# A change to a kernel

A Trainium2 kernel in raw Bass. Each change is traced through the code before it is run; then its result is given, and at the end why.

## The inputs

From the reference program:

~~~python
D_MODEL = 1024
BATCH = 1
SEQ = 256
DEPTH = 1
CHUNK = 64
N_MIXERS = 3
PLE_DIM = 256
D_FF = 4 * D_MODEL
NORM_EPS = 1e-6
SSM_GROUP = 16
SSM_GROUPS = D_MODEL // SSM_GROUP
SSM_STATE = 64
DT_MIN = 1e-3
DT_MAX = 1e-1
CONV_WIDTH = 3
FOX_HEAD_DIM = 64
FOX_HEADS = D_MODEL // FOX_HEAD_DIM
Q_BLOCK = 128
N_SSM_LAYERS = len(range(0, DEPTH, N_MIXERS))
N_CONV_LAYERS = len(range(1, DEPTH, N_MIXERS))
N_FOX_LAYERS = len(range(2, DEPTH, N_MIXERS))
DEPTH_2 = 2
GRID_W = 64
CTX_LEN = 256
HEAD_DIM = 64
BRANCH_WIDTH = D_MODEL // 2
FOURIER_GROUP_DIM = 64
FOURIER_GROUPS = BRANCH_WIDTH // FOURIER_GROUP_DIM
CONV_WIDTH_2 = BRANCH_WIDTH
CONV_KERNEL = 31
GQA_Q_HEADS = BRANCH_WIDTH // HEAD_DIM
GQA_GROUP = 4
GQA_KV_HEADS = GQA_Q_HEADS // GQA_GROUP
DIFF_QK_DIM = HEAD_DIM
DIFF_V_DIM = 2 * HEAD_DIM
DIFF_HEADS = BRANCH_WIDTH // DIFF_V_DIM
N_BRANCH = 4
FFN_HIDDEN = -(-8 * D_MODEL // (3 * 256)) * 256
ROPE_BASE = 10000.0
AXIS_ROT_DIM = HEAD_DIM // 2
EPS = 1e-6
def setup_inputs(seed=0):
    out = dict(first_inputs(seed))
    for name, value in second_inputs(seed + 1).items():
        if name != "x":
            out[name + "_2"] = value
    return out
def setup_inputs(seed=0):
    import zlib
    import numpy as np
    out = dict(_drawn_inputs(seed))
    spreads = {}
    factors = {'norm_ple': 8.0,
     'ssm_lam_re': 8.0,
     'ssm_lam_im': 2.874,
     'ssm_log_dt': 2.889,
     'ssm_b_re': 3.976,
     'ssm_b_im': 3.963,
     'ssm_c_re': 4.088,
     'ssm_c_im': 3.996,
     'norm_mix_2': 8.0,
     'conv_b_2': 8.0,
     'conv_ln_g_2': 8.0,
     'conv_ln_b_2': 8.0,
     'q_norm_2': 8.0,
     'k_norm_2': 8.0,
     'lam_q1_2': 4.267,
     'lam_k1_2': 3.067,
     'lam_q2_2': 3.862,
     'lam_k2_2': 5.504,
     'diff_norm_2': 8.0,
     'norm_ffn_2': 6.947,
     'final_norm_2': 2.908}
    for name, (base, spread) in spreads.items():
        noise = np.random.default_rng([zlib.crc32(name.encode()), seed]).standard_normal(out[name].shape)
        drawn = base * np.exp(spread * noise) if base else spread * noise
        out[name] = __import__('jax').numpy.asarray(drawn.astype(out[name].dtype))
    for name, factor in factors.items():
        out[name] = (out[name] * factor).astype(out[name].dtype)
    return out
~~~

## The kernel

This version passes the check below. Parts that the changes do not touch are left out, as marked.

~~~python
from contextlib import ExitStack
import numpy as np
import concourse.bass as bass
from concourse import mybir
F32 = mybir.dt.float32
F32R = mybir.dt.float32r
I32 = mybir.dt.int32
ALU = mybir.AluOpType
ACT = mybir.ActivationFunctionType
AX_X = mybir.AxisListType.X
P = 128
D = 1024
KD = D // P
SEQ = 256
CTX = 256
# ... lines 16 to 18 left out
GROUPS, GH, STATE = 64, 16, 64
CH = 8
NCH = SEQ // CH
PAIRS = GROUPS // 2
LAYERS = 2
BW = 512
TAPS = 31
# ... lines 26 to 30 left out
V_NMIX2, V_NFFN2, V_FIN2, V_CB, V_LG, V_LB, V_C, V_CC, V_DN = 384, 400, 416, 424, 432, 440, 448, 456, 464
C_ID, C_DFT, C_DIM, C_ROPE, C_EYE, C_SEL, C_END = 0, 128, 640, 896, 1024, 1040, 1072
C_REP, C_CHK, C_ALL = 1072, 1200, 1216
REP, CHK = 128, 256
# ... lines 35 to 61 left out
        self.eng, self.sem, self.n = eng, sem, 0
    def add(self, ins):
        ins.then_inc(self.sem, 1)
        self.n += 1
        return ins
    def value(self):
        return self.n
    def wait(self):
        self.eng.wait_ge(self.sem, self.value())
# ... lines 71 to 75 left out
def build(nc, A, out, spill):
    ctx = ExitStack()
    with ctx:
        base = [nc.sbuf_base]
        def at(name, shape, dt=F32, offset=None):
# ... lines 81 to 89 left out
        def sb(name, shape, dt=F32):
            return at(name, shape, dt)[0]
        def sem(name):
            return ctx.enter_context(nc.semaphore(name))
        const = sb("const", [P, C_END])
        ones = sb("ones", [P, P])
        vecs = sb("vecs", [P, 480])
# ... lines 97 to 104 left out
        xh = sb("xh", [P, KD, SEQ + CTX], F32R)
        xl = sb("xl", [P, KD, SEQ + CTX], F32R)
# ... lines 107 to 110 left out
        ident = const[:, C_ID:C_ID + P]
        gb = ctx.enter_context(nc.psum_tensor("gb", [P, 4, 512], F32))
        mb = ctx.enter_context(nc.psum_tensor("mb", [P, 4, 512], F32))
# ... lines 114 to 128 left out
        F = part_b("F", [P, 2, 8, 2, CH, GH])
        V = part_b("V", [P, NCH, 2, PAIRS])
        w1 = part_b("w1", [P, 4, 2, P])
# ... lines 132 to 134 left out
        gl = at("gl", [P, KD, 512], F32, offset=arena0)[0][:, :, 256:512].rearrange("p (s k) t -> p s k t", s=2)
        part_c = area(arena0 + 32768 + 8192, arena0 + 32768 + 16384)
        aP = part_c("aP", [P, CH + 1, 2, PAIRS])
        sq = part_c("sq", [P, D])
        tE = sq
        ss = part_c("ss", [P, 4, 2])
        chk = part_c("chk", [P, 2, GH])
        fac = part_c("fac", [P, NCH])
        sine = part_c("sine", [P, 1])
        part_w = area(arena0 + 32768 + 16384, arena0 + 65536)
        Bb = part_w("Bb", [P, 2, PAIRS, GH])
        Ct = part_w("Ct", [P, 2, PAIRS, 2 * GH])
        pw = part_w("pw", [P, CH + 1, 2, PAIRS])
        aS = part_w("aS", [P, 2, 2, PAIRS])
        part_d = area(arena1, end)
        E = part_d("E", [P, PAIRS, 2, CH, GH])
        toep_at = part_d.mark[0]
        toep = part_d("toep", [P, CH, GROUPS, GH])
        Fg = [F[:, 0], F[:, 1], F2, E[:, 24:32]]
# ... lines 154 to 158 left out
        U = part_d("U", [P, GROUPS, NCH])
        gain = at("gain", [P, PAIRS, GH], F32, offset=u_at)[0]
        s_at = part_d.mark[0]
        S = part_d("S", [P, NCH, 2, PAIRS])
        Bn = at("Bn", [P, 2, PAIRS, GH], F32, offset=s_at)[0]
        zeros = at("zeros", [P, GROUPS, GH], F32, offset=s_at + 4096)[0]
        Db = x[0:GH, 0:4, SEQ:SEQ + 256].rearrange("p k (g h) -> p k g h", h=GH)
        Dg = x[0:GH, 4:8, SEQ:SEQ + 256].rearrange("p k (g h) -> p k g h", h=GH)
        KT = at("KT", [P, 4, 2, 256], F32, offset=arena0)[0]
        part_d.mark[0] = (end - 3008) // 32 * 32
        sc = part_d("sc", [P, KD, 62])
# ... lines 170 to 248 left out
        s_small = sem("selectors_loaded")
        s_tab = sem("tables_loaded")
        s_pw = sem("powers_ready")
        s_aP = sem("chunk_powers_ready")
# ... lines 253 to 260 left out
        s_vc = sem("vectors_copied")
        s_Ctc = sem("c_copied")
        s_lc = sem("lambda_copied")
        s_th = sem("silu_tanh_ready")
        s_chk = sem("rstd_by_chunk_ready")
        s_fp5 = sem("factors_multiplied")
        s_fac = sem("factors_copied")
        s_F0 = sem("F_row_zero_copied")
        s_h32 = [sem(f"x_by_chunk_loaded{j}") for j in range(CH // 2)]
# ... lines 270 to 272 left out
        s_ac = sem("ada_group_copied")
# ... lines 274 to 286 left out
        s_sc = sem("silu_c_ready")
        s_F = sem("F_ready")
        s_w1t = sem("F_transposed")
        s_w1 = sem("w1_copied")
        s_w1u = sem("w1_used")
        s_E = sem("E_ready")
        s_ss = sem("squares_summed")
        s_U = sem("U_transposed")
        s_Uc = sem("U_copied")
        s_Vc = sem("V_copied")
        s_sk = sem("skip_ready")
        s_S = sem("states_ready")
        s_K = sem("K_multiplied")
        s_Kc = sem("K_copied")
        s_KT = sem("K_transposed_multiplied")
        s_KTc = sem("K_transposed_copied")
        s_yv = sem("Y_transposed_to_features")
        s_T = sem("toeplitz_placed")
        s_T0 = sem("toeplitz_zeroed")
        s_Y = sem("Y_multiplied")
        s_y2 = sem("y_squared")
        s_yw = sem("gelu_argument")
        s_yt = sem("gelu_tanh")
        s_yg = sem("gelu_ready")
        s_xh = sem("operand_hi")
        s_xl = sem("operand_lo")
# ... lines 313 to 382 left out
        s_vz = sem("vectors_cleared")
# ... lines 384 to 396 left out
        glu = A["ssm_w_glu"][0]
# ... lines 398 to 404 left out
        p_glu = phase("glu", 8, 4, lambda it, j: cols(glu, it * 512 + (j // 2) * 256 + (0 if j % 2 else D)),
# ... lines 406 to 462 left out
        GROUPS_ADA = ((0, 12), (12, 24), (24, 40), (40, 48))
        FIRST_ADA = GROUPS_ADA[0][1]
# ... lines 465 to 486 left out
        def home(n, T):
            o = HOME.get(n, 0) if T == SEQ else 0
            return slice(o, o + T)
# ... lines 490 to 497 left out
            r = rawv(p.g[it * p.body + j] % RING, p.kts[j], p.cols)
            return r[:, :, h * P:h * P + P] if p.cols == 256 else r[:, h * kt:(h + 1) * kt, :]
        def split_half(t, p, j, h):
            kt, n = half_shape(p, j)
# ... lines 502 to 508 stand in the diff
        def load(sp, g):
            if g == 0:
                sp.wait_ge(s_U, 1)
            if g >= RING:
                last = RINGSEQ[g - RING]
                if last[0] == "ada":
                    sp.wait_ge(ada_used, last[1] + 1)
                else:
                    sp.wait_ge(w_ready, 2 * (last[1].m0 + last[2] + 1))
            now = RINGSEQ[g]
            if now[0] == "ada":
                l, b = divmod(now[1], ADA)
                sp.dma_start(rawv(g % RING, KD), cols(wada[l], b * 256)).then_inc(landed[g % RING], 16)
            else:
                p, (it, j) = now[1], divmod(now[2], now[1].body)
                if in_two(g):
                    for e, src in enumerate(p.halves(it, j)):
                        sp.dma_start(rawv(g % RING, p.kts[j], p.cols)[64 * e:64 * e + 64], src)\
# ... lines 527 to 537 stand in the diff
        for g in range(len(RINGSEQ)):
            landed_by.append((landed_by[g - RING] if g >= RING else 0) + (32 if in_two(g) else 16))
        def ring_landed(eng, g):
            eng.wait_ge(landed[g % RING], landed_by[g])
        def has_landed(eng, p, it, j):
            ring_landed(eng, p.g[it * p.body + j])
        ada_acc = [gb[:, 3, 0:256], mb[:, 2, 0:256], mb[:, 3, 0:256], mb[:, 2, 0:256]]
        ada_out = [gb[:, 3, 256:320], mb[:, 2, 256:320], mb[:, 3, 256:320], mb[:, 2, 320:384]]
        def ada_block(pe, n):
            i, (n0, n1) = next((i, g) for i, g in enumerate(GROUPS_ADA) if g[0] <= n < g[1])
            ring_landed(pe, ada_g[n])
            if n == n0 and i == 3:
                pe.wait_ge(s_mod, 2)
            W, b, o = rawv(ada_g[n] % RING, KD), n - n0, ada_acc[i]
            for k in range(KD):
                c = 32 * (k % 4)
                ins = nc.tensor.matmul(o[c:c + 32, :], sc[:, k, 30 - 2 * b:62 - 2 * b], W[:, k, :],
                                       start=(b == 0 and k < 4), stop=(n == n1 - 1 and k >= 4))
            ins.then_inc(ada_used, 1)
        def ada_copy(act, i):
            act.wait_ge(ada_used, GROUPS_ADA[i][1])
            act.wait_ge(s_at, i)
            nc.scalar.copy(adat[:, :], ada_acc[i]).then_inc(s_ac, 1)
        def ada_select(pe, i):
            pe.wait_ge(s_ac, i + 1)
            for b in range(2):
# ... lines 564 to 569 stand in the diff
            a, h = FINAL[n]
            eng.wait_ge(s_on2, n + 1)
            hs = slice(512 * h, 512 * h + 512)
            eng.dma_start(out[0, a * P:(a + 1) * P, hs], onat[:, a, hs]).then_inc(s_out, 16)
        @block.sync
        def _(sp):
            sp.dma_start(const[:, 0:C_DFT], A["consts"][:, 0:C_DFT]).then_inc(s_const, 16)
# ... lines 577 to 585 left out
            sp.dma_start(lnat[:, 0, :], A["ssm_lam_re"][0].rearrange("(q g) p -> q (g p)", g=2)).then_inc(s_lnat, 16)
            sp.wait_ge(s_lnat, 16 * 3)
            xc = A["x"][0].rearrange("(c j) d -> j c d", j=CH)
            for ri, name in enumerate(("ssm_b_re", "ssm_b_im")):
                bn = A[name][0].rearrange("(q g) p h -> (g p) q h", g=2)
                for r in range(2):
                    sp.dma_start(Bn[:, ri, 16 * r:16 * r + 16, :], bn[:, 16 * r:16 * r + 16, :]).then_inc(s_Bn, 16)
            rowg = A["norm_mix"][0].rearrange("(q g h) -> g q h", g=2, h=GH)
            for g in range(2):
                sp.dma_start(gain[64 * g:64 * g + 64, :, :], rowg[g].partition_broadcast(64)).then_inc(s_Bn, 16)
            for j in range(CH):
                sp.dma_start(h32[:, CH - 1 - j, :], xc[j]).then_inc(s_h32[j // 2], 16)
            sp.dma_start(xnat[:, :, :], A["x"][0].rearrange("(a p) d -> p a d", p=P)).then_inc(s_xnat, 16)
            c_im = A["ssm_c_im"][0].rearrange("(r q g) h p -> r g q h p", r=4, g=2)
            for r in range(4):
                for g in range(2):
                    sp.dma_start(cnat[:, 1, r, 64 * g:64 * g + 64], c_im[r, g]).then_inc(s_gn, 16)
            sp.dma_start(const[:, C_EYE:C_END], A["consts"][:, C_EYE:C_END]).then_inc(s_small, 16)
            sp.dma_start(const[:, REP:CHK + GH], A["consts"][:, C_REP:C_ALL]).then_inc(s_small, 16)
            sp.wait_ge(s_vz, 1)
            nd = 0
            for r, n, k in vec:
                sp.dma_start(vnat[r:r + k, 0, :], rows(n)).then_inc(s_vnat, 16)
# ... lines 609 to 614 left out
            for n, k in vec3:
                sp.dma_start(vnat[r:r + k, 3, :], rows(n)).then_inc(s_vnat, 16)
# ... lines 617 to 619 left out
            sp.wait_ge(s_vz, 4)
            sp.wait_ge(s_ss, 1)
            sp.wait_ge(s_ct5, 1)
            for j in range(CH - 1):
                low = GH * (CH - 1 - j)
                sp.dma_start(toep[0:low, j, :, :], zeros[0:low, :, :]).then_inc(s_T0, 16)
            for g in range(len(RINGSEQ)):
# ... lines 627 to 634 stand in the diff
                        sp.wait_ge(s_xf, l + 1)
                        sp.dma_start(spill[:, :, 0:layer_T(l)], here).then_inc(s_xs, 16)
                    if g == L2[l]["b", 3].g[6]:
                        sp.wait_ge(s_xs, 16 * (l + 1))
                        sp.wait_ge(s_ott, l + 1)
                        sp.dma_start(here, spill[:, :, 0:layer_T(l)]).then_inc(s_xd, 16)
                load(sp, g)
            for n in range(1, len(FINAL), 2):
                final_store(sp, n)
            sp.wait_ge(s_out, 16 * 4)
        def unit_view(p, j, T):
            return gb[:, 2 * unit(p, j)[0], 0:T]
# ... lines 647 to 652 left out
        def wait_drained(eng, p, it, j, more=0):
# ... lines 654 to 665 left out
        def split_hi(act, g, h):
            p, it, j = g
            m = p.m0 + it * p.body + j
            has_landed(act, p, it, j)
            if m >= 2:
                act.wait_ge(mm_done, 2 * (m - 2) + h + 1)
            nc.scalar.copy(split_half(wh, p, j, h), raw_half(p, it, j, h)).then_inc(hi_ready, 1)
# ... lines 673 to 682 left out
        def gemm_act(act, p, evac, before=None, tail=None, split_first=True):
# ... lines 684 to 813 left out
        def rsqrt(T1, ms, y, t, ib, total, scale, eps, wide=None):
            def step(ins):
                T1.add(ins)
                T1.wait()
# ... lines 818 to 831 left out
            def step(ins):
                T1.add(ins)
                T1.wait()
# ... lines 835 to 895 left out
        def squares(T1, ring, f, nf, ts, more=None):
# ... lines 897 to 902 left out
            dst = ring[:, a, ts] if f < 2 else ring[:, f % 2:f % 2 + nf, ts]
# ... lines 904 to 917 left out
        def operand_act(act, n, ring, shift=None):
            _, T, _ = NORMS[n]
            for k in range(KD):
# ... lines 921 to 923 left out
                else:
                    for i, part in enumerate(parts(T)):
                        dst = xh[:, k, home(n, T) if T == SEQ else part]
# ... lines 927 to 929 left out
        def norm_dve(dve, T1, n, gain, ring, dg, shift=None):
# ... lines 931 to 935 left out
            for k in range(KD + 1):
# ... lines 937 to 943 left out
                if k:
                    dve.wait_ge(s_xh, op0[n] + k)
                    for i, part in enumerate(parts(T)):
                        here = home(n, T) if T == SEQ else part
# ... lines 948 to 1335 left out
        def branch4(pe, l, b, before=None):
# ... lines 1337 to 1386 left out
        def transposes_dve(dve, l, kind, i0, i1):
            for i in range(i0, i1):
                src, hi, lo, w, ntk, scale = tlist(l, kind)[i]
# ... lines 1390 to 1400 left out
        def ffn2_pe(pe, p, T, pairs, after=None):
# ... lines 1402 to 1564 left out
            def step(ins):
                D1.add(ins)
                D1.wait()
# ... lines 1568 to 1592 left out
        def layer_dve(dve, D1, l):
# ... lines 1594 to 1599 left out
            def step(ins):
                D1.add(ins)
                D1.wait()
# ... lines 1603 to 1676 left out
            def grouped_heads():
                all_drained(dve, q["gq"])
                here = gq if ns == 2 else mb
                yield from head_norm(here, BW, nt, qkg[:, l, 0, :], tmpg, squared=ns == 1)
                yield from rotate(here, BW, tmpg, into=None if ns == 2 else gq)
            def tap_steps():
                for k in range(TAPS):
                    for f in range(4):
# ... lines 1685 to 1690 left out
                        else:
# ... lines 1692 to 1694 left out
                            src, dst = m if k > FROM_PSUM else a, m if FROM_PSUM <= k < TAPS - 1 else a
# ... lines 1696 to 1700 left out
            FROM_PSUM = (TAPS_FIRST + TAPS_ZF + TAPS_EARLY + TAPS_DFT + 3 * TAPS_0) // 4
# ... lines 1702 to 1753 left out
            def branch_dve(b, between=None):
                p = q["b", b]
                for it in range(2):
                    for j in range(0, 4, 2):
# ... lines 1758 to 1764 left out
                        dst = mix[:, 2 * pair:2 * pair + 2, 0:T]
# ... lines 1766 to 1868 left out
            for half in range(2):
                for i in range(1 + half):
                    p, f0 = q["f1", half, i], ffn_pair0(l, half, i)
                    t0 = 4 * 2 * i if half else 0
                    for it in range(p.n // p.body):
                        for j in range(0, p.body, 2):
# ... lines 1875 to 1882 left out
                            dve.sem_inc(drained[unit(p, j + 1)[0]], 1)
                            dve.sem_inc(s_fp, 1)
                            dve.wait_ge(s_fh, pair + 1)
                            t = t0 + 4 * it + j
                            v.scalar_tensor_tensor(fhl[:, t:t + 2, home("layer", T)], two(pr2, s_, T), 0.5,
                                                   fhh[:, t:t + 2, home("layer", T)].bitcast(F32),
                                                   ALU.mult, ALU.subtract).then_inc(s_fl, 1)
# ... lines 1890 to 1892 left out
            dve.sem_inc(s_res, 1)
# ... lines 1894 to 1902 left out
        def _(act):
            A1 = Tally(act, s_act)
# ... lines 1905 to 1909 left out
            nc.scalar.copy(sm[:, 0:3, :], mb[:, 1, 0:96].rearrange("p (a q) -> p a q", a=3)).then_inc(s_lc, 1)
            act.wait_ge(s_lc, 1)
            A1.add(nc.scalar.activation(sm[:, 3, :], sm[:, 2, :], ACT.Exp))
            A1.wait()
            act.sem_inc(s_dt, 1)
            act.wait_ge(s_mag, 1)
            A1.add(nc.scalar.activation(sm[:, 6, :], sm[:, 4, :], ACT.Exp))
            A1.wait()
# ... lines 1918 to 1921 left out
            A1.wait()
            act.sem_inc(s_sin, 1)
            for j in range(CH):
                if j % 2 == 0:
                    act.wait_ge(s_h32[j // 2], 32)
                nc.scalar.copy(xg[:, :, CH - 1 - j, :], h32[:, CH - 1 - j, :].rearrange("p (g h) -> p g h", h=GH))\
                    .then_inc(s_xg, 1)
            act.wait_ge(s_xnat, 16)
            for a in range(2):
                if a:
                    A1.wait()
                A1.add(nc.scalar.activation(w1[:, :, :, :].rearrange("p a r m -> p (a r m)"), xnat[:, a, :], ACT.Square,
                                            accum_out=ss[:, 0, a:a + 1]))
            A1.wait()
# ... lines 1936 to 1941 stand in the diff
                    act.wait_ge(s_U, 1)
                if r == 2:
# ... lines 1944 to 2011 stand in the diff
            act.dma_start(pnat[:, :, :], A["p"][0, 0].rearrange("(a p) d -> p a d", p=P)).then_inc(s_p, 16)
            operand_act(act, 0, sqr)
            def relu(it, j):
                multiplied(act, p_m1, it, j)
                nc.scalar.activation(two(th, j % 2, SEQ), gview(p_m1, j, SEQ), ACT.Relu)\
                    .then_inc(drained[unit(p_m1, j)[0]], 1)
                act.wait_ge(s_r, 4 * it + (j + 1))
                nc.scalar.copy(hidh[:, slice(it * 8 + 2 * j, it * 8 + 2 * j + 2), :], two(pr, j % 2, SEQ)).then_inc(s_rq, 1)
            gemm_act(act, p_m1, relu)
            ada_copy(act, 1)
            gemm_act(act, p_m2, lambda it, j: None, tail=lambda: squares_act(act, 1, sqr), split_first=False)
            act.wait_ge(s_pn, 1)
            nc.scalar.copy(pth[:, :, :], gb[:, 3, :].rearrange("p (k t) -> p k t", k=2)).then_inc(s_ph, 1)
# ... lines 2025 to 2049 left out
        def _(pool):
            nc.gpsimd.memset(vnat[:, :, :], 0.0).then_inc(s_vz, 1)
            nc.gpsimd.memset(ones[:, :], 1.0).then_inc(s_ones, 1)
            nc.gpsimd.memset(sc[:, :, :], 0.0).then_inc(s_vz, 1)
            nc.gpsimd.memset(Ct[:, :, :, GH:], 0.0).then_inc(s_vz, 1)
            nc.gpsimd.memset(zeros[:, :, :], 0.0).then_inc(s_vz, 1)
# ... lines 2056 to 2071 left out
            for n, lo in ((1, 2), (2, 3), (4, 5)):
# ... lines 2073 to 2076 left out
                tmp = sm[:, 20:20 + n, :]
# ... lines 2078 to 2084 left out
            def e_half(r, ri):
                q = slice(8 * r, 8 * r + 8)
                shape = [P, 8, CH, GH]
                pj = [pw[:, 1:CH + 1, k, q].rearrange("p j q -> p q j").unsqueeze(3).to_broadcast(shape) for k in range(2)]
                lw = [Ct[:, k, q, 0:GH].unsqueeze(2).to_broadcast(shape) for k in range(2)]
                tmp = tE[:, :].rearrange("p (q j h) -> p q j h", q=8, h=GH)
                dst = E[:, 8 * r:8 * r + 8, ri, :, :]
                P1.add(g_.tensor_tensor(dst, pj[0], lw[ri], ALU.mult))
                pstep(g_.tensor_tensor(tmp, pj[1], lw[1 - ri], ALU.mult))
                pstep(g_.tensor_tensor(dst, dst, tmp, (ALU.add, ALU.subtract)[ri]))
# ... lines 2095 to 2194 left out
        def _(pe):
# ... lines 2196 to 2201 left out
            nc.tensor.transpose(mb[:, 1, 64:96], lnat[:, 2, :], ident[0:PAIRS, 0:PAIRS]).then_inc(s_lt, 1)
# ... lines 2203 to 2208 left out
            for k in range(KD):
                for a in range(2):
                    ins = nc.tensor.transpose(gb[:, k // 2, (k % 2) * 256 + a * P:(k % 2) * 256 + a * P + P],
                                              xnat[:, a, k * P:k * P + P], ident)
            ins.then_inc(s_xt, 1)
            pe.wait_ge(s_lc, 1)
            pe.wait_ge(s_xg, CH)
            for g in range(GROUPS):
                ins = nc.tensor.transpose(mb[:, g // 16, (g % 16) * NCH:(g % 16) * NCH + NCH],
# ... lines 2218 to 2334 stand in the diff
                        pe.wait_ge(s_xl, 8 * n + k + 1)
                return need
            def selection(group, at):
                return lambda i: ada_select(pe, group) if i == at else None
            gemm_pe(pe, p_glu, SEQ, X2("glu", SEQ), operand(0), selection(0, 0))
            norm_pe(pe, 0, sqr, diag, lambda: ada_block(pe, ada_tail["glu"][3]))
# ... lines 2341 to 2387 left out
        def _(dve):
            D1 = Tally(dve, s_dve)
            v = nc.vector
            def step(ins):
                D1.add(ins)
                D1.wait()
# ... lines 2394 to 2401 left out
            v.tensor_copy(lnat[:, 2, :].rearrange("p (g s) -> p g s", g=2),
                          lnat[:, 3, 0:2].unsqueeze(2).to_broadcast([PAIRS, 2, STATE])).then_inc(s_ldt, 1)
# ... lines 2404 to 2419 left out
            dve.sem_inc(s_ang, 1)
# ... lines 2421 to 2434 left out
            dve.sem_inc(s_pw, 1)
# ... lines 2436 to 2446 left out
            step(v.tensor_tensor(sm[:, 17, :], sm[:, 17, :], sm[:, 18, :], ALU.subtract))
            D1.add(v.tensor_tensor(sm[:, 15, :], sm[:, 15, :], sm[:, 19, :], ALU.mult))
            step(v.tensor_tensor(sm[:, 17, :], sm[:, 17, :], sm[:, 19, :], ALU.mult))
            dve.wait_ge(s_Bn, 16 * 6)
            cf = [sm[:, k, :].unsqueeze(2).to_broadcast([P, PAIRS, GH]) for k in (15, 17)]
            cmul(Bb[:, 0, :, :], Bb[:, 1, :, :], Bn[:, 0, :, :], Bn[:, 1, :, :], cf[0], cf[1],
                 tE[:, 0:PAIRS * GH].rearrange("p (q h) -> p q h", h=GH))
# ... lines 2454 to 2459 stand in the diff
            for a in range(2):
# ... lines 2461 to 2478 stand in the diff
                if r == 3:
                    dve.wait_ge(s_U, 1)
                J = CH - 1
                pv = gb[:, 0, 0:16 * J].rearrange("p (r j q) -> p r j q", r=2, j=J)
                for ri in range(2):
                    D1.add(v.tensor_copy(pv[:, ri], pw[:, 1:CH, ri, 8 * r:8 * r + 8]))
                D1.wait()
                for ri, op in ((0, ALU.subtract), (1, ALU.add)):
                    for q0, q1 in ((0, 3), (3, 6), (6, 8)):
                        n = q1 - q0
                        shape = [P, n, J, GH]
                        tmp = gb[:, 0, 16 * J:16 * J + n * J * GH].rearrange("p (q j h) -> p q j h", q=n, h=GH)
                        pj = [pv[:, k, :, q0:q1].rearrange("p j q -> p q j").unsqueeze(3).to_broadcast(shape)
                              for k in range(2)]
                        lw = [Bb[:, k, 8 * r + q0:8 * r + q1, :].unsqueeze(2).to_broadcast(shape) for k in range(2)]
                        dst = Fg[r][:, q0:q1, ri, 1:CH, :]
                        D1.add(v.tensor_tensor(dst, pj[0], lw[ri], ALU.mult))
# ... lines 2496 to 2507 stand in the diff
                                 fac[:, :].unsqueeze(1).to_broadcast([P, GROUPS, NCH]), ALU.mult))
            dve.sem_inc(s_Uc, 1)
            f_group(1)
            f_group(2)
            f_group(3)
            dve.wait_ge(s_Db, 32)
            step(v.tensor_tensor(Db, Db, Dg, ALU.mult))
# ... lines 2515 to 2526 stand in the diff
            def advance(nxt, cur, add, i, n):
                t = tS[:, 0:n, :, :]
                ar = aP[:, (1, CH)[i], 0, :].unsqueeze(1).unsqueeze(1).to_broadcast([P, n, 2, PAIRS])
                ai = aS[:, i, :, :].unsqueeze(1).to_broadcast([P, n, 2, PAIRS])
# ... lines 2531 to 2546 left out
            dve.wait_ge(s_Vc, 4)
# ... lines 2548 to 2554 left out
            dve.wait_ge(s_E, 3)
            n_c = (G4 - 1, 7, PAIRS)
            c0 = [Sg[:, 1:G4, 0, ri, :].unsqueeze(2).to_broadcast([P, *n_c]) for ri in range(2)]
            pa = [aP[:, 1:CH, ri, :].unsqueeze(1).to_broadcast([P, *n_c]) for ri in range(2)]
            L = [Sg[:, 1:G4, 1:8, ri, :] for ri in range(2)]
            t0, t1 = (a[:, 0:(G4 - 1) * 7 * PAIRS].rearrange("p (g n q) -> p g n q", g=G4 - 1, q=PAIRS)
                      for a in (w1[:, :, :, :].rearrange("p a r m -> p (a r m)"), tE))
            for ri, op in ((0, ALU.subtract), (1, ALU.add)):
                D1.add(v.tensor_tensor(t0, pa[0], c0[ri], ALU.mult))
                step(v.tensor_tensor(t1, pa[1], c0[1 - ri], ALU.mult))
# ... lines 2565 to 2592 stand in the diff
                    gelu_argument(d)
                if d:
                    gelu_lo(d - 1)
            def gated_residual(p, T, more=None):
# ... lines 2597 to 2614 left out
                dve.sem_inc(s_res, 1)
# ... lines 2616 to 2641 left out
            dve.sem_inc(s_res, 1)
            norm_dve(dve, D1, 1, vec(V_NPLE), sqr, diag)
            dve.wait_ge(s_ph, 1)
            v.tensor_tensor(ptl[:, :, :], gb[:, 3, :].rearrange("p (k t) -> p k t", k=2), pth[:, :, :].bitcast(F32),
                            ALU.subtract).then_inc(s_pl, 1)
# ... lines 2647 to 2675 left out
def kernel(**inputs):
# ... lines 2677 to 2680 left out
    for name in _INS + ["consts"]:
        a = np.ascontiguousarray(shape_constants() if name == "consts" else inputs[name])
        arrays[f"in_{name}"] = a
        A[name] = nc.dram_tensor(f"in_{name}", a.shape, mybir.dt.from_np(a.dtype), kind="ExternalInput").ap()
# ... lines 2685 to 2689 left out
~~~

## The check

Each version is built for the chip and then run in the instruction-level simulator with its race detector on. The run must end, and the outputs must be finite and agree with the reference within bounds. A version can fail by a data race, a semaphore race, a deadlock, NaN or inf, wrong values, a read of memory that it has not written, or a refusal by the build. The simulator fills memory that was never written with NaN and refuses most reads of bytes that still belong to an earlier tile.

## Change 1, to the kernel above

~~~diff
--- before.py
+++ after.py
@@ -502,7 +502,6 @@
             o = h * (SLOT // 2)
             return t[:, (p.m0 + j) % 2, o:o + kt * n].rearrange("p (k n) -> p k n", k=kt)
         NVEC = 5 + 2 + 9
-        TOEP_AT = 7
         TABLES_AT = 40
         def layer_T(l):
             return SEQ + CTX if l == 0 else SEQ
@@ -527,11 +526,12 @@
                             .then_inc(landed[g % RING], 16)
                     return
                 sp.dma_start(rawv(g % RING, p.kts[j], p.cols), p.src(it, j)).then_inc(landed[g % RING], 16)
-        def toep_dma(sp):
-            sp.wait_ge(s_Kc, 2)
+        def toep_dma(act, i):
+            act.wait_ge(s_Kc, 2 * (i + 1))
+            here = slice(32 * i, 32 * i + 32)
             for j in range(CH - 1):
                 low = GH * (CH - 1 - j)
-                sp.dma_start(toep[low:P, j, :, :], toep[0:P - low, CH - 1, :, :]).then_inc(s_T, 16)
+                act.dma_start(toep[low:P, j, here, :], toep[0:P - low, CH - 1, here, :]).then_inc(s_T, 16)
         def in_two(g):
             return RINGSEQ[g][0] == "w" and RINGSEQ[g][1].halves is not None and RINGSEQ[g][2] % 2 == 1
         landed_by = []
@@ -564,6 +564,15 @@
                 ins = nc.tensor.matmul(ada_out[i][:, 32 * b:32 * b + 32], adat[:, b * P:b * P + P],
                                        const[:, C_SEL:C_END], start=True, stop=True)
             ins.then_inc(s_at, 1)
+        def lag_view(i, b):
+            return mb[:, 1 + 2 * i, 256 * b:256 * b + 256]
+        v_bank = [mb[:, 0, :], mb[:, 1, :], mb[:, 2, :], mb[:, 0, :]]
+        def turn_bank(q):
+            return (gb[:, 2, :], mb[:, 3, :], gb[:, 1, :])[q % 3] if q < 24 else gb[:, 1 + q % 2, :]
+        def y_view(d):
+            return mb[:, 2 + d % 2, 0:SEQ]
+        def gated_view(d):
+            return mb[:, 2 + d % 2, SEQ:2 * SEQ]
         block = ctx.enter_context(nc.Block())
         FINAL = [(a, h) for a in range(2) for h in range(2)]
         def final_store(eng, n):
@@ -627,8 +636,6 @@
                 if g == TABLES_AT:
                     sp.wait_ge(s_fp5, 1)
                     sp.dma_start(const[:, C_DFT:C_EYE], A["consts"][:, C_DFT:C_EYE]).then_inc(s_tab, 16)
-                if g == TOEP_AT:
-                    toep_dma(sp)
                 for l in range(LAYERS):
                     here = x[:, :, 0:layer_T(l)]
                     if g == L2[l]["zf"].g[1]:
@@ -1936,6 +1943,20 @@
             act.sem_inc(s_ss, 1)
             act.wait_ge(s_xt, 1)
             nc.scalar.copy(x[:, :, 0:SEQ], gb[:, :, :].rearrange("p b (k t) -> p (b k) t", k=2)).then_inc(s_x1, 1)
+            def copy_lags(i):
+                act.wait_ge(s_K, i + 1)
+                lags = toep[:, CH - 1, :, :].rearrange("p (q b) h -> p b q h", b=2)
+                for b in range(2):
+                    nc.scalar.copy(lags[:, b, 16 * i:16 * i + 16, :],
+                                   lag_view(i, b).rearrange("p (q h) -> p q h", h=GH))\
+                        .then_inc(s_Kc, 1)
+                toep_dma(act, i)
+            def turn_lags(i):
+                act.wait_ge(s_KT, i + 1)
+                banks = ((mb[:, 1, :], mb[:, 3, :]), (gb[:, 1, :], gb[:, 2, :]))[i]
+                for b in range(2):
+                    ins = nc.scalar.copy(KT[:, 2 * i:2 * i + 2, b, :], banks[b].rearrange("p (r n) -> p r n", r=2))
+                ins.then_inc(s_KTc, 1)
             def f_row_zero(r):
                 act.wait_ge(s_Bb, 1)
                 if r == 3:
@@ -1944,68 +1965,67 @@
                     act.wait_ge(s_vt, 1)
                 for ri in range(2):
                     nc.scalar.copy(Fg[r][:, :, ri, 0, :], Bb[:, ri, 8 * r:8 * r + 8, :]).then_inc(s_F0, 1)
+            f_row_zero(0)
+            f_row_zero(1)
+            act.wait_ge(s_fp5, 1)
+            nc.scalar.copy(fac[:, :], gb[:, 3, 0:NCH]).then_inc(s_fac, 1)
             act.wait_ge(s_ct5, 1)
             act.wait_ge(s_vz, 3)
             nc.scalar.copy(Ct[:, 0, :, 0:GH], gb[:, 1, :].rearrange("p (q h) -> p q h", h=GH)).then_inc(s_Ctc, 1)
             nc.scalar.mul(Ct[:, 1, :, 0:GH], gb[:, 2, :].rearrange("p (q h) -> p q h", h=GH), -1.0).then_inc(s_Ctc, 1)
-            act.wait_ge(s_fp5, 1)
-            nc.scalar.copy(fac[:, :], gb[:, 3, 0:NCH]).then_inc(s_fac, 1)
-            f_row_zero(0)
-            f_row_zero(1)
             act.wait_ge(s_vt, 1)
             nc.scalar.copy(vecs[:, :], gb[:, 1, 0:480]).then_inc(s_vc, 1)
-            act.wait_ge(s_vc, 1)
-            act.wait_ge(s_vz, 2)
-            A1.add(nc.scalar.activation(sc[:, :, 30:31], vecs[:, V_C:V_C + 8].rearrange("p (k o) -> p k o", o=1),
-                                        ACT.Tanh, scale=0.5))
-            A1.add(nc.scalar.activation(sc[:, :, 31:32], vecs[:, V_CC:V_CC + 8].rearrange("p (k o) -> p k o", o=1),
-                                        ACT.Tanh, scale=0.5))
-            A1.wait()
-            act.sem_inc(s_th, 1)
+            def silu_tanh():
+                act.wait_ge(s_vc, 1)
+                act.wait_ge(s_vz, 2)
+                A1.add(nc.scalar.activation(sc[:, :, 30:31], vecs[:, V_C:V_C + 8].rearrange("p (k o) -> p k o", o=1),
+                                            ACT.Tanh, scale=0.5))
+                A1.add(nc.scalar.activation(sc[:, :, 31:32], vecs[:, V_CC:V_CC + 8].rearrange("p (k o) -> p k o", o=1),
+                                            ACT.Tanh, scale=0.5))
+                A1.wait()
+                act.sem_inc(s_th, 1)
             def v_copy(r):
                 act.wait_ge(s_w1u, 8 * (r + 1))
                 nc.scalar.copy(V[:, :, :, 8 * r:8 * r + 8].rearrange("p c r q -> p q r c"),
-                               mb[:, r, :].rearrange("p (q r c) -> p q r c", r=2, c=NCH)).then_inc(s_Vc, 1)
-            f_row_zero(2)
-            f_row_zero(3)
+                               v_bank[r].rearrange("p (q r c) -> p q r c", r=2, c=NCH)).then_inc(s_Vc, 1)
             for q in range(PAIRS):
+                if q == 4:
+                    silu_tanh()
+                if q in (12, 20):
+                    f_row_zero(2 + (q - 12) // 8)
+                if q == 24:
+                    turn_lags(0)
                 act.wait_ge(s_w1t, q + 1)
                 if q >= 4:
                     act.wait_ge(s_w1u, q - 3)
-                nc.scalar.copy(w1[:, q % 4, :, :], gb[:, 1 + q % 2, 0:256].rearrange("p (r m) -> p r m", r=2))\
+                nc.scalar.copy(w1[:, q % 4, :, :], turn_bank(q)[:, 0:256].rearrange("p (r m) -> p r m", r=2))\
                     .then_inc(s_w1, 1)
                 if q % 8 == 0 and q:
                     v_copy(q // 8 - 1)
             v_copy(3)
-            for i, banks in enumerate((gb[:, 1:3, :], mb[:, 2:4, :])):
-                act.wait_ge(s_KT, i + 1)
-                nc.scalar.copy(KT[:, 2 * i:2 * i + 2, :, :], banks.rearrange("p b (r n) -> p r b n", r=2))\
-                    .then_inc(s_KTc, 1)
-            act.wait_ge(s_K, 1)
-            lags = toep[:, CH - 1, :, :].rearrange("p (q b) h -> p b q h", b=2)
-            for b in range(2):
-                nc.scalar.copy(lags[:, b, :, :], mb[:, b, :].rearrange("p (q h) -> p q h", h=GH)).then_inc(s_Kc, 1)
+            copy_lags(0)
+            turn_lags(1)
+            copy_lags(1)
             def gelu_square(d):
                 act.wait_ge(s_yv, d + 1)
-                nc.scalar.activation(gl[:, d % 2, 1, :], gl[:, d % 2, 0, :], ACT.Square).then_inc(s_y2, 1)
+                nc.scalar.activation(gl[:, d % 2, 1, :], y_view(d), ACT.Square).then_inc(s_y2, 1)
             def gelu_tanh(d):
                 act.wait_ge(s_yw, d + 1)
                 nc.scalar.activation(gl[:, d % 2, 2, :], gl[:, d % 2, 1, :], ACT.Tanh,
                                      scale=0.7978845608028654 * 0.044715).then_inc(s_yt, 1)
             def gelu_hi(d):
                 act.wait_ge(s_yg, d + 1)
-                nc.scalar.mul(xh[:, d, home("glu", SEQ)], gl[:, d % 2, 3, :], 0.5).then_inc(s_xh, 1)
+                nc.scalar.mul(xh[:, d, home("glu", SEQ)], gated_view(d), 0.5).then_inc(s_xh, 1)
             for d in range(KD):
                 gelu_square(d)
                 if d:
                     gelu_hi(d - 1)
                 gelu_tanh(d)
-                if d == 5:
+                if d == 3:
                     act.wait_ge(s_E, 4)
                     act.wait_ge(s_S, 1)
-                if d > 4:
-                    for h in ((0, 1), (0,), (1,))[d - 5]:
-                        split_hi(act, (p_glu, 0, (0, 1, 1)[d - 5]), h)
+                if 3 <= d < 7:
+                    split_hi(act, (p_glu, 0, (d - 3) // 2), (d - 3) % 2)
             gelu_hi(KD - 1)
             ada_copy(act, 0)
             gemm_act(act, p_glu, pair_tanh(act, p_glu, SEQ), tail=lambda: squares_act(act, 0, sqr), split_first=False)
@@ -2218,117 +2238,129 @@
                                           xg[:, g, :, :], ident[0:NCH, 0:NCH])
             ins.then_inc(s_U, 1)
             pe.wait_ge(s_x1, 1)
+            pe.wait_ge(s_small, 32)
+            pe.wait_ge(s_chk, 1)
+            for a in range(2):
+                ins = nc.tensor.matmul(gb[:, 3, GH * a:GH * a + GH], const[:, REP:CHK], chk[:, a, :], start=True, stop=True)
+            ins.then_inc(s_fp5, 1)
             pe.wait_ge(s_cnat, 16 * 8)
             pe.wait_ge(s_gn, 16 * 8)
             for ri in range(2):
                 for r in range(4):
                     ins = nc.tensor.transpose(gb[:, 1 + ri, r * P:r * P + P], cnat[:, ri, r, :], ident)
             ins.then_inc(s_ct5, 1)
-            pe.wait_ge(s_small, 32)
-            pe.wait_ge(s_chk, 1)
-            for a in range(2):
-                ins = nc.tensor.matmul(gb[:, 3, GH * a:GH * a + GH], const[:, REP:CHK], chk[:, a, :], start=True, stop=True)
-            ins.then_inc(s_fp5, 1)
             pe.wait_ge(s_vnat, 16 * NVEC)
             pe.wait_ge(s_Ctc, 2)
             for a in range(4):
                 ins = nc.tensor.transpose(gb[:, 1, a * P:a * P + P], vnat[:, a, :], ident)
             ins.then_inc(s_vt, 1)
             warm(2, 2)
-            pe.wait_ge(s_vc, 1)
             def w1_transposes(q):
                 if q % 8 == 0:
                     pe.wait_ge(s_F, q // 8 + 1)
                     pe.wait_ge(s_F0, 2 * (q // 8 + 1))
-                if q >= 2:
-                    pe.wait_ge(s_w1, q - 1)
+                if q == 2:
+                    pe.wait_ge(s_vc, 1)
+                if q >= 3:
+                    pe.wait_ge(s_w1, q - 2 if q < 26 else q - 1)
                 for ri in range(2):
-                    ins = nc.tensor.transpose(gb[:, 1 + q % 2, ri * P:ri * P + P],
-                                              Fg[q // 8][:, q % 8, ri, :, :], ident)
+                    ins = nc.tensor.transpose(turn_bank(q)[:, ri * P:ri * P + P], Fg[q // 8][:, q % 8, ri, :, :], ident)
                 ins.then_inc(s_w1t, 1)
             lo_, hi_ = slice(0, 64), slice(64, 128)
             def v_products(q):
                 pe.wait_ge(s_w1, q + 1)
+                if q == 24:
+                    pe.wait_ge(s_Vc, 1)
                 for ri in range(2):
                     for g in range(2):
                         c = (q % 8) * 64 + ri * 32
-                        ins = nc.tensor.matmul(mb[64 * g:64 * g + 64, q // 8, c:c + NCH],
+                        ins = nc.tensor.matmul(v_bank[q // 8][64 * g:64 * g + 64, c:c + NCH],
                                                w1[:, q % 4, ri, 64 * g:64 * g + 64], U[:, 2 * q + g, :],
                                                start=True, stop=True)
                 ins.then_inc(s_w1u, 1)
-            pe.wait_ge(s_Uc, 1)
-            for q in range(PAIRS + 1):
-                if q < PAIRS:
-                    w1_transposes(q)
-                if q:
-                    v_products(q - 1)
-                if q in (8, 16, 24):
-                    if q == 8:
-                        pe.wait_ge(s_sc, 1)
-                    ada_block(pe, q // 8 - 1)
             halves = (lo_, hi_)
             def k_products(i):
-                banks = (gb[:, 1:3, :], mb[:, 2:4, :])[i]
+                banks = ((mb[:, 1, :], mb[:, 3, :]), (gb[:, 1, :], gb[:, 2, :]))[i]
                 for blk in range(4):
                     for ri in range(2):
                         for c in range(4):
                             q = 16 * i + 4 * blk + c
                             for b, rows in enumerate(halves):
-                                ins = nc.tensor.matmul(banks[32 * c:32 * c + 32, b, P * blk:P * blk + P],
+                                ins = nc.tensor.matmul(banks[b][32 * c:32 * c + 32, P * blk:P * blk + P],
                                                        Ct[rows, ri, q, :],
                                                        Fg[q // 8][rows, q % 8, ri, :, :].rearrange("p j h -> p (j h)"),
                                                        start=(ri == 0), stop=(ri == 1))
                 ins.then_inc(s_KT, 1)
+            def skip_products():
+                pe.wait_ge(s_KTc, 1)
+                pe.wait_ge(s_sk, 1)
+                for i in range(2):
+                    for b in range(2):
+                        nc.tensor.matmul(lag_view(i, b), ident[0:GH, :],
+                                         Db[:, 2 * i:2 * i + 2].rearrange("p k (q b) h -> p b k q h", b=2)[:, b],
+                                         start=(b == 0), stop=False)
             def k_back(i):
                 pe.wait_ge(s_KTc, i + 1)
                 pick = ident.rearrange("p (c h) -> p c h", h=32)[:, :, 0:GH]
                 for blk in range(4):
                     for b in range(2):
-                        o = 64 * (4 * i + blk)
+                        o = 64 * blk
                         r, h = 2 * i + blk // 2, blk % 2
-                        ins = nc.tensor.matmul(mb[:, b, o:o + 64], KT[:, r, b, P * h:P * h + P], pick,
-                                               start=False, stop=(i == 1 and blk == 3))
-                if i == 1:
-                    ins.then_inc(s_K, 1)
-            pe.wait_ge(s_Ctc, 2)
+                        ins = nc.tensor.matmul(lag_view(i, b)[:, o:o + 64], KT[:, r, b, P * h:P * h + P], pick,
+                                               start=False, stop=(blk == 3 and b == 1))
+                ins.then_inc(s_K, 1)
+            BEFORE = {8: (0, 1), 16: (2, 3, 4), 24: (5,)}
+            pe.wait_ge(s_Uc, 1)
+            for q in range(PAIRS + 1):
+                for n in BEFORE.get(q, ()):
+                    if n == 0:
+                        pe.wait_ge(s_sc, 1)
+                    ada_block(pe, n)
+                if q == 24:
+                    pe.wait_ge(s_w1, 24)
+                    pe.wait_ge(s_Vc, 2)
+                    k_products(0)
+                if q < PAIRS:
+                    w1_transposes(q)
+                if q:
+                    v_products(q - 1)
+                if q == 29:
+                    skip_products()
+                if q == 30:
+                    k_back(0)
             pe.wait_ge(s_w1, PAIRS)
-            k_products(0)
-            pe.wait_ge(s_Vc, 4)
             k_products(1)
-            pe.wait_ge(s_sk, 1)
-            for b in range(2):
-                nc.tensor.matmul(mb[:, b, :], ident[0:GH, :],
-                                 Db.rearrange("p k (q b) h -> p b k q h", b=2)[:, b], start=True, stop=False)
-            k_back(0)
+            for n in (6, 7):
+                ada_block(pe, n)
             k_back(1)
-            for n in range(3, 6):
+            for n in range(8, FIRST_ADA):
                 ada_block(pe, n)
-            pe.wait_ge(s_S, 1)
             pe.wait_ge(s_T0, 16 * (CH - 1))
-            pe.wait_ge(s_T, 16 * (CH - 1))
-            pe.wait_ge(s_Kc, 2)
             pe.wait_ge(s_Vc, 4)
             def y_products(d):
                 if d >= 2:
                     pe.wait_ge(s_yv, d - 1)
                 if d % 2 == 0:
                     pe.wait_ge(s_E, d // 2 + 1)
-                o = [[mb[32 * c:32 * c + 32, 2 * (d % 2) + b, 0:P] for b in range(2)] for c in range(4)]
+                if d % 4 == 0:
+                    pe.wait_ge(s_Kc, 4)
+                    pe.wait_ge(s_T, 16 * (CH - 1) * (d // 4 + 1))
+                o = [[mb[32 * c:32 * c + 32, d % 2, b * P:b * P + P] for b in range(2)] for c in range(4)]
                 for b in range(2):
                     for c in range(4):
                         g = 2 * (4 * d + c) + b
-                        nc.tensor.matmul(o[c][b], U[:, g, :], toep[:, :, g, :], start=True, stop=False)
+                        nc.tensor.matmul(o[c][b], U[:, g, :], toep[:, :, g, :], start=(b == 0), stop=False)
+                if d == 0:
+                    pe.wait_ge(s_S, 1)
                 for ri in range(2):
                     for c in range(4):
                         q = 4 * d + c
                         for b, rows in enumerate(halves):
                             ins = nc.tensor.matmul(o[c][b], S[rows, :, ri, q], E[rows, q, ri, :, :],
-                                                   start=False, stop=(ri == 1))
+                                                   start=False, stop=(ri == 1 and b == 1))
                 ins.then_inc(s_Y, 1)
             for d in range(KD):
                 y_products(d)
-                if 6 + d < FIRST_ADA:
-                    ada_block(pe, 6 + d)
             def operand(n):
                 def need(it, j, k):
                     if j == 0 and it == 0:
@@ -2454,6 +2486,18 @@
             step(v.tensor_tensor(Bb[:, :, :, :], Bb[:, :, :, :],
                                  gain[:, :, :].unsqueeze(1).to_broadcast([P, 2, PAIRS, GH]), ALU.mult))
             dve.sem_inc(s_Bb, 1)
+            def outer(dst, r, low, ri, op):
+                q, J = slice(8 * r, 8 * r + 8), dst.shape[2]
+                shape = [P, 8, J, GH]
+                pj = [pw[:, 1:J + 1, k, q].rearrange("p j q -> p q j").unsqueeze(3).to_broadcast(shape) for k in range(2)]
+                lw = [low[:, k, q, 0:GH].unsqueeze(2).to_broadcast(shape) for k in range(2)]
+                tmp = tE[:, 0:8 * J * GH].rearrange("p (q j h) -> p q j h", q=8, h=GH)
+                D1.add(v.tensor_tensor(dst, pj[0], lw[ri], ALU.mult))
+                step(v.tensor_tensor(tmp, pj[1], lw[1 - ri], ALU.mult))
+                step(v.tensor_tensor(dst, dst, tmp, op))
+            for ri, op in ((0, ALU.subtract), (1, ALU.add)):
+                outer(Fg[0][:, :, ri, 1:CH, :], 0, Bb, ri, op)
+            dve.sem_inc(s_F, 1)
             dve.wait_ge(s_ss, 1)
             rsqrt(D1, ss[:, 1, :], ss[:, 2, :], ss[:, 3, :], ss[:, 0, :], ss[:, 0, :], 1.0 / D, EPS)
             dve.wait_ge(s_small, 32)
@@ -2461,18 +2505,12 @@
                 D1.add(v.tensor_scalar(chk[:, a, :], const[:, CHK:CHK + GH], ss[:, 2, a:a + 1], None, ALU.mult))
             D1.wait()
             dve.sem_inc(s_chk, 1)
-            def outer(dst, j0, r, low, op0, op1):
-                q = slice(8 * r, 8 * r + 8)
-                pj = [pw[:, j0:j0 + CH, ri, q][:, 0:dst[0].shape[2]].rearrange("p j q -> p q j").unsqueeze(3)
-                      .to_broadcast([P, 8, dst[0].shape[2], GH]) for ri in range(2)]
-                lw = [low[:, ri, q, 0:GH].unsqueeze(2).to_broadcast([P, 8, dst[0].shape[2], GH]) for ri in range(2)]
-                tmp = tE[:, 0:8 * dst[0].shape[2] * GH].rearrange("p (q j h) -> p q j h", q=8, h=GH)
-                for ri, op in ((0, op0), (1, op1)):
-                    D1.add(v.tensor_tensor(dst[ri], pj[0], lw[ri], ALU.mult))
-                    step(v.tensor_tensor(tmp, pj[1], lw[1 - ri], ALU.mult))
-                    step(v.tensor_tensor(dst[ri], dst[ri], tmp, op))
+            dve.wait_ge(s_aP, 1)
+            for i, n in enumerate((1, CH)):
+                D1.add(v.tensor_scalar(aS[:, i, 0, :], aP[:, n, 1, :], -1.0, None, ALU.mult))
+                D1.add(v.tensor_copy(aS[:, i, 1, :], aP[:, n, 1, :]))
             def f_group(r):
-                if r == 0:
+                if r == 1:
                     dve.wait_ge(s_x1, 1)
                 if r == 2:
                     dve.wait_ge(s_vt, 1)
@@ -2496,12 +2534,12 @@
                         step(v.tensor_tensor(tmp, pj[1], lw[1 - ri], ALU.mult))
                         step(v.tensor_tensor(dst, dst, tmp, op))
                 dve.sem_inc(s_F, 1)
-            def e_group(r):
-                dve.wait_ge(s_K, 1)
-                dve.wait_ge(s_E, 3)
-                outer([E[:, 8 * r:8 * r + 8, ri, :, :] for ri in range(2)], 1, r, Ct, ALU.add, ALU.subtract)
-                dve.sem_inc(s_E, 1)
-            f_group(0)
+            def e_half(r, ri):
+                if ri == 0:
+                    dve.wait_ge(s_K, 2)
+                outer(E[:, 8 * r:8 * r + 8, ri, :, :], r, Ct, ri, (ALU.add, ALU.subtract)[ri])
+                if ri:
+                    dve.sem_inc(s_E, 1)
             dve.wait_ge(s_U, 1)
             dve.wait_ge(s_fac, 1)
             step(v.tensor_tensor(U[:, :, :], mb[:, :, :].rearrange("p b (g c) -> p (b g) c", c=NCH),
@@ -2515,12 +2553,7 @@
             v.tensor_tensor(Db, Db, const[0:GH, C_EYE:C_SEL].unsqueeze(1).unsqueeze(1)
                             .to_broadcast([GH, 4, 16, GH]), ALU.mult).then_inc(s_sk, 1)
             dve.wait_ge(s_T0, 16 * (CH - 1))
-            D1.add(v.memset(S[:, 0, :, :], 0.0))
-            dve.wait_ge(s_aP, 1)
-            for i, n in enumerate((1, CH)):
-                D1.add(v.tensor_scalar(aS[:, i, 0, :], aP[:, n, 1, :], -1.0, None, ALU.mult))
-                D1.add(v.tensor_copy(aS[:, i, 1, :], aP[:, n, 1, :]))
-            D1.wait()
+            step(v.memset(S[:, 0, :, :], 0.0))
             G4 = NCH // 8
             Sg = S[:, :, :, :].rearrange("p (g i) r q -> p g i r q", i=8)
             Vg = V[:, :, :, :].rearrange("p (g i) r q -> p g i r q", i=8)
@@ -2565,28 +2598,29 @@
                 step(v.tensor_tensor(L[ri], L[ri], t0, ALU.add))
                 step(v.tensor_tensor(L[ri], L[ri], t1, op))
             dve.sem_inc(s_S, 1)
-            e_group(3)
             def turn_y(d):
                 dve.wait_ge(s_Y, d + 1)
-                v.transpose(gl[:, d % 2, 0, :].rearrange("p (c j) -> p j c", j=CH),
-                            mb[:, 2 * (d % 2):2 * (d % 2) + 2, 0:P].rearrange("p a (j h) -> p j a h", j=CH))\
+                v.transpose(y_view(d).rearrange("p (c j) -> p j c", j=CH),
+                            mb[:, d % 2, 0:2 * P].rearrange("p (a j h) -> p j a h", a=2, j=CH))\
                     .then_inc(s_yv, 1)
             def gelu_argument(d):
                 dve.wait_ge(s_y2, d + 1)
-                y, w = gl[:, d % 2, 0, :], gl[:, d % 2, 1, :]
+                y, w = y_view(d), gl[:, d % 2, 1, :]
                 v.scalar_tensor_tensor(w, w, 1.0 / 0.044715, y, ALU.add, ALU.mult).then_inc(s_yw, 1)
             def gelu_gate(d):
                 dve.wait_ge(s_yt, d + 1)
-                y, t, g = (gl[:, d % 2, k, :] for k in (0, 2, 3))
+                y, t, g = y_view(d), gl[:, d % 2, 2, :], gated_view(d)
                 v.scalar_tensor_tensor(g, t, 1.0, y, ALU.add, ALU.mult).then_inc(s_yg, 1)
             def gelu_lo(d):
                 dve.wait_ge(s_xh, d + 1)
-                v.scalar_tensor_tensor(xl[:, d, home("glu", SEQ)], gl[:, d % 2, 3, :], 0.5,
+                v.scalar_tensor_tensor(xl[:, d, home("glu", SEQ)], gated_view(d), 0.5,
                                        xh[:, d, home("glu", SEQ)].bitcast(F32),
                                        ALU.mult, ALU.subtract).then_inc(s_xl, 1)
             for d in range(KD + 1):
                 if d < KD:
                     turn_y(d)
+                if d < 2:
+                    e_half(3, d)
                 if d:
                     gelu_gate(d - 1)
                 if d < KD:
~~~

### Trace

**1. Inventory in diff order.**
- TOEP_AT goes. `toep_dma(act, i)` now moves 32 groups per call, on the ACT queue, with all increments on `s_T`.
- `lag_view` is mb banks 1 and 3. `v_bank` is mb 0, 1, 2, 0. `turn_bank` is gb2, mb3, gb1, then gb1/gb2 from q=24. `y_view` and `gated_view` are mb 2/3.
- SP loses its toeplitz call.
- ACT gets `copy_lags` and `turn_lags`, and `fac` is copied before Ct. `silu_tanh` moves to q=4 and row zeros 2/3 to q=12/20. GELU reads PSUM, and the weight split starts at d=3.
- PE issues fp5 before ct5, starts K products at q=24, halves skip and `k_back`, moves the ada blocks, and packs Y two per bank.
- DVE gets F group 0 through `tE`, an earlier `aS`, and `e_half(3, ·)` inside the GELU loop.

**2. Does DVE's new `tE` scratch collide with Pool's `e_half`, which also uses `tE`?** DVE finishes group 0 through `step` waits before `dve.sem_inc(s_chk, 1)`. PE waits `s_chk` before fp5 and issues the ct5 transposes later. ACT waits `s_fp5` and `s_ct5` before writing Ct. Pool's `e_half` reads Ct, so its data can only exist after DVE has left `tE`. Pool's own wait lines are left out.

**3. Turn banks.** q=0 uses gb2, already freed by `s_Ctc` 2. q=1 uses mb3, freed by `s_Uc`. q=2 uses gb1 and waits `s_vc`. q=3 reuses gb2 with `s_w1` 1. At q=24 PE first waits `s_w1` 24, so q=23 on gb1 and q=22 on mb3 have been copied. q=25 takes gb2, last used at q=21. q=26 takes gb1 with `s_w1` 25, so q=24 is out. q=31 takes gb2 with `s_w1` 30, so q=29 is out. All are free.

**4. Deadlock at q=24?** ACT stops in `turn_lags(0)` on `s_KT` 1. PE's `k_products(0)` needs `s_w1` 24 and `s_Vc` 2. ACT supplied those at q=23 and q=16, before it stopped. The q=8 ada wait needs `s_sc`; ACT's half, `silu_tanh`, runs at q=4, which needs only transposes 0 to 3. Row zeros at q=12 and q=20 precede PE's demand at q=16 and q=24, and PE runs at most three transposes ahead. No cycle appears in the printed lines.

**5. V and lag banks.** `v_products(24)` re-enters mb0 and waits `s_Vc` 1. mb1 and mb3 take K products after `s_Vc` 2 and `s_w1` 24. At q=29 the skip products wait `s_KTc` 1, so both banks have been read. In each bank b=0 has `start` and b=1 does not. On the Trainium skill's PSUM page, `first_mm` clears the bank's bits for the quadrants written and a later write without it overwrites clear columns. So b=1's columns 256..511 are overwritten rather than added to stale sums. `k_back(1)` writes mb3 and ACT reads mb1 for lags 0, which are different banks.

**6. KT over F.** KT is 4·2·256·4 = 8192 bytes at arena0. `turn_lags(0)` writes it after `s_KT` 1, when products 0 have read Fg[0] and Fg[1]; `turn_lags(1)` follows `s_KT` 2. Its first copy carries no increment of its own, but ACT's queue is strict FIFO and the second copy signals.

**7. Does `copy_lags(0)` overwrite F2 while `k_products(1)` reads it?** F2's place is left out. F2 is 8 KiB, while one toep slot is 4 KiB, so inside toep it would touch a slot j<7. The zero DMAs fill those without any wait shared with `f_group(2)`. A place inside toep would already be unordered, so it is not there.

**8. Y and GELU.** Banks mb0/mb1 are free after `s_Vc` 4 and `s_Kc` 4. In each quadrant b=0 clears and b=1 fills clear columns 128..255, then the S products add. For d=0: `turn_y` writes mb2, ACT's square waits `s_yv` 1, and the argument waits `s_y2` 1. At d=1 DVE writes mb3, gates d=0 on mb2, then ACT's `gelu_hi(0)` waits `s_yg` 1 and `gelu_lo(0)` waits `s_xh` 1. `turn_y(2)` comes back to mb2 after that, so ACT has left it. Each DVE instruction has one PSUM tensor input, and PSUM writes are fp32. At the end, d=7, the same chain holds.

**9. `e_half(3, ·)`.** It overwrites Fg[3] after `s_K` 2, which follows `k_products(1)`. `s_E` 4 is raised in DVE's d=1 trip, before PE asks at d=6 and ACT at d=3.

**10. The split `s_T`.** Each call issues seven DMAs: `act.dma_start(toep[low:P, j, here, :], ...).then_inc(s_T, 16)`, so each half contributes 112. PE at d=0 waits `s_Kc` 4, then `s_T` for 16·7·1 = 112; at d=4 it waits 224. ACT issues batch 0, runs `turn_lags(1)`, copies lags 1, and issues batch 1 after `s_Kc` 4. Does any line make batch 1 wait for batch 0 to land? `toep_dma` waits only `s_Kc`, and `turn_lags(1)` waits only `s_KT` and `copy_lags(1)` only `s_K`. None waits `s_T`. Batch 1 may therefore be in flight while PE is at 112.

**11. Does one queue order them?** The Trainium skill's DMA page says completion is not FIFO per issuing engine, and that two in-flight DMAs sharing a semaphore can satisfy an intermediate count early. Six DMAs of batch 0 plus increments from batch 1 give 112 with one batch-0 slot unfinished. PE then reads `toep[:, :, g, :]` for g=0..7 unordered. The old form waited for the full total of one batch, which had no such mixture. The 224 wait at d=4 is total and sound. The x loads use separate `s_h32[j // 2]` semaphores for their prefixes; `s_T` does not.

**12. Weighing.** The slot, bank and deadlock questions close on named waits. The wait for 112 on `s_T` can be met by increments of either batch on every build, whatever the timing. The expected first failure is a semaphore race there, with the unordered toep read as its consequence. The remaining doubt is whether the simulator treats DMAs of one queue as ordered.

Verdict before the run: it fails with a semaphore race (chance of passing: 27 in 100).

### Result

The version failed with a semaphore race.

~~~text
SemaphoreRace: PE (I-5485) waits for semaphore $163 toeplitz_placed >= 112, which can be met by Activation (I-948) (incremented it to 16), Activation (I-949) (incremented it to 32), Activation (I-950) (incremented it to 48), Activation (I-951) (incremented it to 64), Activation (I-952) (incremented it to 80), Activation (I-953) (incremented it to 96), Activation (I-954) (incremented it to 112) and also by Activation (I-962) (incremented it to 128), Activation (I-963) (incremented it to 144), Activation (I-964) (incremented it to 160), Activation (I-965) (incremented it to 176), Activation (I-966) (incremented it to 192), Activation (I-967) (incremented it to 208), Activation (I-968) (incremented it to 224): on hardware the wait may pass after either.
~~~

## Trying a fix

Steps 10 and 11 found this fault: toeplitz_placed is s_T, 112 is PE's wait at d=0, I-948 to I-954 are batch 0, and I-962 to I-968 are batch 1. A wait for s_T on ACT before batch 1 orders those later increments after the counted ones and needs no additional semaphore.

~~~diff
--- before.py
+++ after.py
@@ -529,4 +529,6 @@
         def toep_dma(act, i):
             act.wait_ge(s_Kc, 2 * (i + 1))
+            if i:
+                act.wait_ge(s_T, 16 * (CH - 1) * i)
             here = slice(32 * i, 32 * i + 32)
             for j in range(CH - 1):
~~~

ACT now issues batch 1 only after all seven batch 0 DMAs have raised s_T to 112, so PE's 112 can mean only batch 0. Batch 0 waits for s_Kc 2 alone, already met, so no cycle arises. The totals stay 112 and 224. The remaining risk is a second fault hidden by the first, in the new PSUM layout or the left-out placements of F2 and the weight halves. Chance of passing: 77 in 100.

The patched version failed with a data race.

~~~text
PsumBankConflict: PSUM bank conflict (core 0): PE WRITE(mb) and the earlier PE WRITE(mb) both use PSUM bank 4, partitions 0-31, and nothing orders them: the earlier instruction is PE instruction #549 and engine PE is only synchronized with PE instructions through #508. PSUM collision: two Tensor Engine matmuls from different row tiles (stationary operands at SBUF partitions 0 and 64, tiling mode 64x32) write the same PSUM bank quadrant (partitions 0-31 and 0-31) without ordering. The PE array runs different row tiles of one tiling mode concurrently; on trn2 this is NRT error 1004 (PSUM_COLLISION) at 4 or more fp32 columns per matmul and silently wrong sums at 1-2 columns. Order the two with a semaphore wait, or put them on different banks. (neuron-cc's scheduler fences such pairs, in a pass concourse does not run; Tile serializes the accesses to each PSUM bank.)
[cut]
~~~

### A second try, on top of the first

The semaphore race is gone; a fault hidden behind it now shows. The message is cut, but bank 4 is mb bank 0, since gb holds banks 0 to 3. Change 1 put both Y halves there: o uses mb[..., d % 2, b * P:b * P + P], where b formerly chose the bank. The state products alternate S rows 0:64 and 64:128, so row tiles 0 and 64 write one quadrant with no wait between them. Toeplitz products use all 128 rows, and k_products gives each half its own bank. The repair needs one completion wait per d between the halves. All b=0 products go first, then PE waits, then b=1 follows. s_w1u serves: it ends at PAIRS, so its printed waits, 32 at most, stay met, and the s_Y counts are unchanged.

~~~diff
--- before.py
+++ after.py
@@ -2355,10 +2355,13 @@
                 if d == 0:
                     pe.wait_ge(s_S, 1)
-                for ri in range(2):
-                    for c in range(4):
-                        q = 4 * d + c
-                        for b, rows in enumerate(halves):
+                for b, rows in enumerate(halves):
+                    for ri in range(2):
+                        for c in range(4):
+                            q = 4 * d + c
                             ins = nc.tensor.matmul(o[c][b], S[rows, :, ri, q], E[rows, q, ri, :, :],
                                                    start=False, stop=(ri == 1 and b == 1))
+                    if b == 0:
+                        ins.then_inc(s_w1u, 1)
+                        pe.wait_ge(s_w1u, PAIRS + d + 1)
                 ins.then_inc(s_Y, 1)
             for d in range(KD):
~~~

PE completes matmuls in order, so the increment after the last b=0 product covers all eight, and the b=1 row tile cannot overlap them. The count is 32 + d + 1, raised by PE itself, so it cannot deadlock. Bank reuse at d + 2 stays behind s_yv. Each address keeps its order of sums. What remains is a third fault not yet reached, perhaps in the GELU banks or left-out placements. Chance of passing: 77 in 100.

The patched version passed the check.

The runs confirm both cures: the 112 on `s_T` now counts batch 0 alone, and the row tiles of the state products no longer share a bank quadrant unordered. The patched version was not run on a chip. It keeps the split batches and the packed banks. It gives up the overlap of batch 1 with batch 0 and, within each d, of the two row tiles. A semaphore per batch, as `s_h32` has one per pair of loads, would keep the first overlap.

## Why change 1 failed

The first fault falls under a rule of the Trainium skill's DMA page: two DMAs in flight on one semaphore can meet a partial count before the earlier one has fully landed. Before the change there was one batch, and PE waited for its full total.

The second fault was hidden behind it. As the message reports, TensorE writes from different row tiles of one tiling mode must not reach one PSUM bank and quadrant at the same time, and software has to order them. Issue order from one engine is not enough, because the array runs different row tiles of one tiling mode concurrently. Before the change, `2 * (d % 2) + b` gave each `b` its own bank, so the two row tiles never met.

A chip can be harmed by either fault. PE may read `toep[:, :, g, :]` of groups 0 to 31 before it lands, and colliding row tiles raise error 1004, since each of these products writes 128 fp32 columns. Change 1 was not run on a chip.

The trace in hindsight. Steps 10 and 11 decided the first failure, and they hold. The result settles the doubt left in step 12: the checker does not take DMAs from one issuing engine as completing in order.

Step 8 examined the packed Y banks for the clearing of bits and for reuse, but it did not ask which rows the state products take. `S[rows, :, ri, q]` alternates between two row tiles, and both now write the same bank quadrant. The trace therefore missed an independent second fault, and step 12 closed the bank questions too early.

Step 2 rests partly on Pool's left-out waits and step 6 on the unprinted place of `F`. Step 7 infers where `F2` is not, because the line that places it is left out. The patched version keeps the order of `copy_lags(0)` and `turn_lags(1)`, and it passed, so the check found no fault in that order.

To carry over. When one batch of DMAs is split into several that share a semaphore, check every wait below the combined total: unless something makes the later batch start after the earlier has landed, or after the wait itself has passed, that partial count does not show which batch arrived. When outputs are packed into fewer PSUM banks, check also which operand rows each matmul uses: two different row tiles of one tiling mode that write one bank quadrant need a wait or an explicit drain between them, or a bank each.
